# Expert-gate exponentials moved from the Scalar engine to a GPSIMD power, with new slots for the powers and for the gate values

A Trainium2 kernel in raw Bass, reviewed for correctness before it was run.

## The reference

~~~python
import math
import jax, jax.numpy as jnp
from jax import lax
import numpy as np
D_MODEL = 1024
BATCH = 1
SEQ = 256
DEPTH = 2
N_MIXERS = 3
N_ATTN_LAYERS = len(range(0, DEPTH, N_MIXERS))
N_CONV_LAYERS = len(range(1, DEPTH, N_MIXERS))
N_SGU_LAYERS = len(range(2, DEPTH, N_MIXERS))
ATTN_HEADS = 8
ATTN_HEAD_DIM = D_MODEL // (2 * ATTN_HEADS)
Q_BLOCK = 128
REL_BUCKETS = 32
REL_MAX_DIST = 128
CONV_WIDTH = 3
SGU_CHUNK = 128
SGU_GROUPS = 8
SGU_GROUP_DIM = D_MODEL // SGU_GROUPS
PEER_HEADS = 8
PEER_NKEYS = 128
PEER_EXPERTS = PEER_NKEYS * PEER_NKEYS
PEER_KEY_DIM = 256
PEER_HALF = PEER_KEY_DIM // 2
PEER_TOPK = 16
PEER_TOKEN_BLOCK = 128
EPS = 1e-6
kernel_name = "hybrid_diffattn_shortconv_gmlp_peer"
F32 = jnp.float32
def rmsnorm(x, g):
    xf = x.astype(F32)
    y = xf * lax.rsqrt(jnp.mean(xf * xf, axis=-1, keepdims=True) + EPS)
    return (y * g.astype(F32)).astype(x.dtype)
def rel_bucket(dist):
    n = jnp.maximum(dist, 0)
    max_exact = REL_BUCKETS // 2
    nf = jnp.maximum(n, 1).astype(F32)
    large = max_exact + (jnp.log(nf / max_exact) / math.log(REL_MAX_DIST / max_exact)
                         * (REL_BUCKETS - max_exact)).astype(jnp.int32)
    large = jnp.minimum(large, REL_BUCKETS - 1)
    return jnp.where(n < max_exact, n, large)
def lambda_init_fn(layer_idx):
    return 0.8 - 0.6 * math.exp(-0.3 * layer_idx)
def diff_attention(h, w_qkv, q_gain, k_gain, lam_q1, lam_k1, lam_q2, lam_k2, sub_gain, w_o,
                   rel_bias, lam_init):
    B, S, D = h.shape
    H, DH = ATTN_HEADS, ATTN_HEAD_DIM
    qkv = h @ w_qkv
    q = rmsnorm(qkv[..., :D].reshape(B, S, H, 2, DH), q_gain)
    k = rmsnorm(qkv[..., D:2 * D].reshape(B, S, H, 2, DH), k_gain)
    v = qkv[..., 2 * D:].reshape(B, S, H, 2 * DH)
    lam = (jnp.exp(jnp.sum(lam_q1.astype(F32) * lam_k1.astype(F32)))
           - jnp.exp(jnp.sum(lam_q2.astype(F32) * lam_k2.astype(F32))) + lam_init)
    scale = DH ** -0.5
    pos = jnp.arange(S, dtype=jnp.int32)
    outs = []
    for blk in range(S // Q_BLOCK):
        start = blk * Q_BLOCK
        end = start + Q_BLOCK
        dist = pos[start:end, None] - pos[None, :end]
        bias = jnp.transpose(rel_bias[rel_bucket(dist)], (2, 0, 1)).astype(F32)
        logits = (jnp.einsum('bqhmd,bkhmd->bhmqk', q[:, start:end], k[:, :end]).astype(F32) * scale
                  + bias[None, :, None])
        logits = jnp.where(dist >= 0, logits, -jnp.inf)
        p = jax.nn.softmax(logits, axis=-1)
        attn = (p[:, :, 0] - lam * p[:, :, 1]).astype(v.dtype)
        outs.append(jnp.einsum('bhqk,bkhe->bqhe', attn, v[:, :end]))
    o = jnp.concatenate(outs, axis=1)
    o = rmsnorm(o, sub_gain) * (1.0 - lam_init)
    return o.reshape(B, S, D) @ w_o
def short_conv(h, w_in, conv_w, w_out):
    D = h.shape[-1]
    bcx = h @ w_in
    b_gate, c_gate, xin = bcx[..., :D], bcx[..., D:2 * D], bcx[..., 2 * D:]
    z = c_gate * xin
    zc = lax.conv_general_dilated(z, conv_w[:, None, :].astype(z.dtype), window_strides=(1,),
                                  padding=[(CONV_WIDTH - 1, 0)],
                                  dimension_numbers=('NWC', 'WIO', 'NWC'),
                                  feature_group_count=D)
    return (b_gate * zc) @ w_out
def spatial_gating_mlp(h, w_in, v_gain, w_s, b_s, w_out):
    B, S, D = h.shape
    z = jax.nn.gelu(h @ w_in)
    u, v = z[..., :D], rmsnorm(z[..., D:], v_gain)
    v = v.reshape(B, S // SGU_CHUNK, SGU_CHUNK, SGU_GROUPS, SGU_GROUP_DIM)
    mask = jnp.tril(jnp.ones((SGU_CHUNK, SGU_CHUNK), dtype=bool))
    w = jnp.where(mask[None], w_s, 0.0).astype(v.dtype)
    sv = (jnp.einsum('gts,bnsgc->bntgc', w, v)
          + jnp.transpose(b_s, (1, 0))[None, None, :, :, None])
    return (u * sv.reshape(B, S, D)) @ w_out
def peer_ffn(h, w_q, sub_keys, u_tab, v_tab):
    B, S, D = h.shape
    T = B * S
    xt = h.reshape(T, D)
    q = (xt @ w_q).reshape(T, PEER_HEADS, 2, PEER_HALF)
    s = jnp.einsum('thpd,hpkd->thpk', q, sub_keys).astype(F32)
    s_top, i_top = lax.top_k(s, PEER_TOPK)
    cand = (s_top[:, :, 0, :, None] + s_top[:, :, 1, None, :]).reshape(T, PEER_HEADS, -1)
    cand_idx = (i_top[:, :, 0, :, None] * PEER_NKEYS + i_top[:, :, 1, None, :]).reshape(T, PEER_HEADS, -1)
    best, pos = lax.top_k(cand, PEER_TOPK)
    idx = jnp.take_along_axis(cand_idx, pos, axis=-1)
    gates = jax.nn.softmax(best, axis=-1)
    def expert_block(args):
        xb, ib, gb = args
        act = jnp.einsum('chkd,cd->chk', u_tab[ib], xb)
        act = (jax.nn.gelu(act.astype(F32)) * gb).astype(xb.dtype)
        return jnp.einsum('chk,chkd->cd', act, v_tab[ib])
    nb = T // PEER_TOKEN_BLOCK
    out = lax.map(expert_block, (xt.reshape(nb, PEER_TOKEN_BLOCK, D),
                                 idx.reshape(nb, PEER_TOKEN_BLOCK, PEER_HEADS, PEER_TOPK),
                                 gates.reshape(nb, PEER_TOKEN_BLOCK, PEER_HEADS, PEER_TOPK)))
    return out.reshape(B, S, D)
def setup_inputs(seed: int = 0) -> dict:
    key = jax.random.key(seed)
    ks = iter(jax.random.split(key, 32))
    D = D_MODEL
    NA, NC, NS = N_ATTN_LAYERS, N_CONV_LAYERS, N_SGU_LAYERS
    DH = ATTN_HEAD_DIM
    def nrm(shape, scale):
        return jax.random.normal(next(ks), shape, F32) * scale
    return {
        "x": nrm((BATCH, SEQ, D), 1.0),
        "rel_bias": nrm((REL_BUCKETS, ATTN_HEADS), 0.5),
        "norm_mix": 1.0 + nrm((DEPTH, D), 0.02),
        "norm_ffn": 1.0 + nrm((DEPTH, D), 0.02),
        "attn_w_qkv": nrm((NA, D, 3 * D), D ** -0.5),
        "attn_q_gain": 1.0 + nrm((NA, DH), 0.02),
        "attn_k_gain": 1.0 + nrm((NA, DH), 0.02),
        "attn_lam_q1": nrm((NA, DH), 0.1),
        "attn_lam_k1": nrm((NA, DH), 0.1),
        "attn_lam_q2": nrm((NA, DH), 0.1),
        "attn_lam_k2": nrm((NA, DH), 0.1),
        "attn_sub_gain": 1.0 + nrm((NA, 2 * DH), 0.02),
        "attn_w_o": nrm((NA, D, D), D ** -0.5),
        "conv_w_in": nrm((NC, D, 3 * D), D ** -0.5),
        "conv_w": nrm((NC, CONV_WIDTH, D), CONV_WIDTH ** -0.5),
        "conv_w_out": nrm((NC, D, D), D ** -0.5),
        "sgu_w_in": nrm((NS, D, 2 * D), D ** -0.5),
        "sgu_v_gain": 1.0 + nrm((NS, D), 0.02),
        "sgu_w_s": nrm((NS, SGU_GROUPS, SGU_CHUNK, SGU_CHUNK), SGU_CHUNK ** -0.5),
        "sgu_b_s": 1.0 + nrm((NS, SGU_GROUPS, SGU_CHUNK), 0.02),
        "sgu_w_out": nrm((NS, D, D), D ** -0.5),
        "peer_w_q": nrm((DEPTH, D, PEER_HEADS * PEER_KEY_DIM), D ** -0.5),
        "peer_keys": nrm((DEPTH, PEER_HEADS, 2, PEER_NKEYS, PEER_HALF), PEER_HALF ** -0.5),
        "peer_u": nrm((DEPTH, PEER_EXPERTS, D), D ** -0.5),
        "peer_v": nrm((DEPTH, PEER_EXPERTS, D), 0.25),
    }
def reference(x, rel_bias, norm_mix, norm_ffn,
              attn_w_qkv, attn_q_gain, attn_k_gain, attn_lam_q1, attn_lam_k1, attn_lam_q2,
              attn_lam_k2, attn_sub_gain, attn_w_o,
              conv_w_in, conv_w, conv_w_out,
              sgu_w_in, sgu_v_gain, sgu_w_s, sgu_b_s, sgu_w_out,
              peer_w_q, peer_keys, peer_u, peer_v):
    h = x
    for i in range(DEPTH):
        m, j = i % N_MIXERS, i // N_MIXERS
        hn = rmsnorm(h, norm_mix[i])
        if m == 0:
            y = diff_attention(hn, attn_w_qkv[j], attn_q_gain[j], attn_k_gain[j],
                               attn_lam_q1[j], attn_lam_k1[j], attn_lam_q2[j], attn_lam_k2[j],
                               attn_sub_gain[j], attn_w_o[j], rel_bias, lambda_init_fn(i))
        elif m == 1:
            y = short_conv(hn, conv_w_in[j], conv_w[j], conv_w_out[j])
        else:
            y = spatial_gating_mlp(hn, sgu_w_in[j], sgu_v_gain[j], sgu_w_s[j], sgu_b_s[j],
                                   sgu_w_out[j])
        h = h + y
        h = h + peer_ffn(rmsnorm(h, norm_ffn[i]), peer_w_q[i], peer_keys[i], peer_u[i], peer_v[i])
    return h
_drawn_inputs = setup_inputs
def setup_inputs(seed=0):
    import zlib
    import numpy as np
    out = dict(_drawn_inputs(seed))
    spreads = {}
    factors = {'attn_lam_q2': 2.799, 'attn_lam_k2': 5.201, 'attn_lam_k1': 2.87}
    for name, (base, spread) in spreads.items():
        noise = np.random.default_rng([zlib.crc32(name.encode()), seed]).standard_normal(out[name].shape)
        drawn = base * np.exp(spread * noise) if base else spread * noise
        out[name] = __import__('jax').numpy.asarray(drawn.astype(out[name].dtype))
    for name, factor in factors.items():
        out[name] = (out[name] * factor).astype(out[name].dtype)
    return out
~~~

## The kernel before

This version passed the check below.

Parts that the change does not touch are left out, as marked.

~~~python
import math
from contextlib import ExitStack
import numpy as np
import concourse.bass as bass
from concourse import mybir
F32 = mybir.dt.float32
U32 = mybir.dt.uint32
ALU = mybir.AluOpType
ACT = mybir.ActivationFunctionType
AX = mybir.AxisListType
P = 128
D = 1024
SEQ = 256
DEPTH = 2
KT = D // P
HEADS = 8
DH = 64
BUCKETS = 32
MAX_DIST = 128
PH = 8
TOPK = 16
NKEYS = 128
EXPERTS = NKEYS * NKEYS
SLOTS = PH * TOPK
RING = 8
SPLIT = 2
WINDOWS = DEPTH * (SEQ // P)
ALL = WINDOWS * SLOTS
CHUNK = 512
EPS = 1e-6
LAM_INIT = 0.8 - 0.6 * math.exp(-0.3 * 0)
LOW = -3.0e38
MASKED = -1.0e30
def bucket_of_distance():
# ... lines 35 to 37 left out
    nf = np.maximum(n, 1).astype(np.float32)
    large = exact + (np.log(nf / exact) / math.log(MAX_DIST / exact) * (BUCKETS - exact)).astype(np.int32)
    row = np.where(n < exact, n, np.minimum(large, BUCKETS - 1))
    return np.where(dist < 0, BUCKETS, row)
CONSTS = {}
# ... lines 43 to 45 left out
CONST_COLUMNS = sum(size for _, size in CONSTS.values())
def steady_of(n):
    start = (n - 1) * SLOTS
    return {name: start + at for name, at in AT[n].items()}
AT = (
# ... lines 51 to 56 left out
    dict(x=2, in2=6, in4=16, in3=26, in5=36, in0=46, in1=56, z0=25, z1=45, turn_z0=27, turn_z1=47, turn_g0=57, turn_g1=67,
         conv0=38, conv1=50, gain=67, times0=60, times1=69, out00=70, out10=75, out01=79, out11=83, h0=83, f0=85, h1=87, f1=89,
         scale=88, wq0=92, wq1=106, wq2=161, wq3=188),
    dict(x=2, in3=6, in5=15, in2=24, in4=42, in0=51, in1=69, z0=51, z1=25, turn_z0=53, turn_z1=27, turn_g0=62, turn_g1=80,
         conv0=61, conv1=31, gain=80, times0=68, times1=82, out00=77, out10=82, out01=87, out11=91, h0=91, f0=93, h1=95, f1=97,
         scale=96, wq0=98, wq1=108, wq2=132, wq3=156),
)
SECOND_HEAD = 0
FIRST_NORM = 8
LATE_RANK_PROJECT = {1: 0, 2: 34, 3: 59}
QUERY_ORDER = {1: (2, 3, 1, 0)}
RANK_AT = {(0, 3): 75, (1, 2): 133, (1, 3): 149}
HALF = KT // 2
RANK_PIECES = {(0, 1): 1.5, (0, 2): 1.5, (0, 3): 1.25, (1, 0): 2, (2, 0): 1.25, (2, 2): 1.15, (2, 3): 1.15, (3, 0): 1.5}
LATE_IN_PROJECT = {2: 9, 1: 17, 5: 26, 3: 43}
LATE_NORM = {2: 24, 1: 27, 3: 54}
SHARED = {(1, "in", 0), (1, "in", 4), (1, "in", 5), (1, "out", 0), (1, "wq", 0), (1, "wq", 1),
          (3, "in", 1), (3, "in", 2), (3, "in", 3), (3, "in", 5), (3, "out", 0), (3, "out", 1), (3, "wq", 1), (3, "wq", 2), (3, "wq", 3)}
PARTS = 2
DEEP = KT // PARTS
WARM = 3
def chunk_of(n, what, c):
    return QUERY_ORDER[n][c] if what == "wq" and n in QUERY_ORDER else c
def pieces(n, c):
    return RANK_PIECES.get((n, c), 1)
def ranked_at(n, c):
    if (n, c) in RANK_AT:
        return RANK_AT[n, c]
    return 13 + (steady_of(n)[f"wq{c}"] if n else LATE_RANK_PROJECT[c])
def gates_from(n, c):
    return int(15 / pieces(n, c)) + 1
class Pool:
    def __init__(self, banks, written, read):
        self.banks, self.written, self.read = banks, written, read
        self.number = {}
    def begin(self, key):
        self.number[key] = len(self.number)
    def bank(self, key):
        return self.banks[self.number[key] % 2]
    def read_sem(self, key):
        return self.read[self.number[key] % 2]
    def written_sem(self, key):
        return self.written[self.number[key] % 2]
    def times(self, key):
        return self.number[key] // 2
def along(sides, slot):
    for side in sides:
        while side["due"] is not None and side["due"] <= slot:
            side["due"] = next(side["steps"], None)
def begun(*steps):
    return [{"steps": s, "due": 0} for s in steps]
def build(nc, consts, x_rows, x_cols, bias_rows, ffn_rows, w_qkv, w_o, conv_w_in, conv_w_out, peer_w_q, peer_keys, peer_uv, out):
    with ExitStack() as ctx:
        def sb(name, shape, dt=F32):
            return ctx.enter_context(nc.sbuf_tensor(name, shape, dt))
        def psum(name):
            return ctx.enter_context(nc.psum_tensor(name, [P, 512], F32))
        def sem(name):
            return ctx.enter_context(nc.semaphore(name))
        h = sb("h", [P, 2, D])
        xf = sb("xf", [P, 2, D])
        xT = sb("xT", [P, KT, P])
        xT1 = xf[:, 1, :].rearrange("p (k t) -> p k t", k=KT)
# ... lines 120 to 125 left out
        qk_gain, sub_gain, taps = of_const("qk_gain"), of_const("sub_gain"), of_const("taps")
        lam4 = of_const("lam").rearrange("p (i d) -> p i d", i=4)
        ring = sb("ring", [P, RING, 2 * D])
        stream = sb("stream", [P, KT * CHUNK])
        kept = sb("kept", [P, 2, KT * CHUNK])
        work = sb("work", [P, 5 * D])
        rows, scratch, kept_work = work[:, 0:3 * D], work[:, 3 * D:], work[:, D:]
        rows1 = sb("rows1", [P, 2 * D])
        spare = sb("spare", [P, KT * CHUNK])
        vrows = spare[:, 0:2 * D].rearrange("p (b d) -> p b d", b=2)
        bias = spare[:, 2 * D:].rearrange("p (h k) -> p h k", h=HEADS)
        kT = sb("kT", [P, HEADS * SEQ + 16])
        qTa = sb("qTa", [P, HEADS, P])
        yT = qTa
        xTm = [xf[:, b, :].rearrange("p (k t) -> p k t", k=KT) for b in range(2)]
        ex = rows[:, D:3 * D].rearrange("p (i k) -> p i k", i=8)
        attn = scratch[:, 0:D].rearrange("p (i k) -> p i k", i=4)
        aT = scratch[:, D:2 * D].rearrange("p (b i q) -> p b i q", b=2, i=4)
        zT = kT[:, 0:KT * (P + 2)].rearrange("p (c t) -> p c t", c=KT)
        kTh = kT[:, 0:HEADS * SEQ].rearrange("p (b h t) -> p b h t", b=2, h=HEADS)
        qT = sb("qT", [P, 4, P])
        keysT = sb("keysT", [P, 2 * PH, NKEYS])
        score = sb("score", [P, 2, 4, NKEYS])
        pick = sb("pick", [P, 4 * TOPK, TOPK])
        cand = pick[:, 0:2 * TOPK, :].rearrange("p (j a) c -> p j a c", j=2)
        top = sb("top", [P, PH, TOPK])
        top_i = sb("top_i", [P, PH, TOPK], U32)
        top_f = sb("top_f", [P, PH, TOPK])
        kept_slice = sb("kept_slice", [P, CHUNK])
        best = sb("best", [P, PH, TOPK])
        best_e = sb("best_e", [P, 2, TOPK])
        best_s = sb("best_s", [P, 2])
        pos = sb("pos", [P, 2, TOPK], U32)
        pos2 = sb("pos2", [P, 2, 2, TOPK], U32)
        pos_f = sb("pos_f", [P, 2, 2, TOPK])
        row_f = sb("row_f", [P, 2, 2, TOPK])
        idx_f = sb("idx_f", [P, 2, TOPK])
        idx = sb("idx", [P, 2 * SLOTS], U32)
        gates = sb("gates", [P, 2 * SLOTS])
        idx_last = sb("idx_last", [P, 2, SPLIT], U32)
        stat = sb("stat", [P, 8])
        total = sb("total", [P, 1])
        root = sb("root", [P, 8])
        root_t = sb("root_t", [P, 8])
        scale_mix = sb("scale_mix", [P, WINDOWS])
        scale_ffn = sb("scale_ffn", [P, WINDOWS])
        mx = sb("mx", [P, 2, 8])
        sums = sb("sums", [P, 2, 8])
        lam_s = sb("lam_s", [P, 2])
        neg_lam = sb("neg_lam", [P, 1])
        gains = sb("gains", [P, 2])
        dots = sb("dots", [P, RING])
        gelu = sb("gelu", [P, RING])
        weight = sb("weight", [P, RING])
        diag = sb("diag", [P, RING, P])
        acc = [psum("acc0"), psum("acc1")]
        def pool_of(name, banks=None):
            return Pool(banks or [psum(f"{name}0"), psum(f"{name}1")], [sem(f"{name}_written{i}") for i in range(2)],
                        [sem(f"{name}_read{i}") for i in range(2)])
        pp, tt, ss, ff = pool_of("pp"), pool_of("tt"), pool_of("ss"), pool_of("ff", acc)
        x_in = [sem("x_in0"), sem("x_in1")]
        x_cols_in = [sem("x_cols_in0"), sem("x_cols_in1")]
        x_first_in = sem("x_first_in")
# ... lines 189 to 192 left out
        w_in = {place: sem(f"w_in{place}") for place in range(2, 11)}
        holes_in = sem("holes_in")
        slices_in = sem("slices_in")
        w_first_in = [sem(f"w_first_in{i}") for i in range(4)]
        w_second_in = sem("w_second_in")
        warm_ready = sem("warm_ready")
        part_in = [sem(f"part_in{i}") for i in range(PARTS)]
        part_used = sem("part_used")
        v_first_used = sem("v_first_used")
        x_scaled = sem("x_scaled")
        x1_scaled = sem("x1_scaled")
        f_column_copied = sem("f_column_copied")
        mix_scaled = sem("mix_scaled")
        ffn_scaled = sem("ffn_scaled")
        h_ready = sem("h_ready")
        h_finished = sem("h_finished")
        gains_made = sem("gains_made")
        lam_sum = sem("lam_sum")
        lam_exp = sem("lam_exp")
        q_normed = sem("q_normed")
        k_normed = sem("k_normed")
        logit_max = sem("logit_max")
        exps = sem("exps")
        attn_ready = sem("attn_ready")
        y_ready = sem("y_ready")
        yT_ready = sem("yT_ready")
        z_ready = sem("z_ready")
        score_used = sem("score_used")
        idx_ready = sem("idx_ready")
        best_ready = sem("best_ready")
        best_exp = sem("best_exp")
        uv_in = [sem(f"uv_in{i}") for i in range(RING)]
        v_last_in = [sem(f"v_last_in{i}") for i in range(SPLIT)]
        dot_done = sem("dot_done")
        gelu_done = sem("gelu_done")
        weight_ready = sem("weight_ready")
        diag_ready = sem("diag_ready")
        v_used = sem("v_used")
        acc_read = sem("acc_read")
        out_done = sem("out_done")
        dve_step = sem("dve_step")
        out_dram = out.rearrange("a (b p) d -> (a b) p d", p=P)
        uv_dram = peer_uv.rearrange("l e d -> (l e) d")
        half_dram = peer_uv.rearrange("l e (s d) -> (l e s) d", s=2)
        in_dram = [w_qkv[0], conv_w_in[0]]
        out_w_dram = [w_o[0], conv_w_out[0]]
        STREAM = 0
        places = {STREAM: stream[:, :], 6: spare[:, :], 7: kept[:, 0, :], 8: kept[:, 1, :], 9: kept_work, 10: ring[:, 6:8, :].rearrange("p r d -> p (r d)")}
        HOLES, SLICES = 11, 12
        later_keys = kT[:, HEADS * P:HEADS * SEQ]
        holes = [(yT[:, 0:4, :].rearrange("p k t -> p (k t)"), 0, 1), (yT[:, 4:KT, :].rearrange("p k t -> p (k t)"), 1, 1),
                 (later_keys, 2, 2), (rows1[:, CHUNK:4 * CHUNK], 4, 3), (vrows[:, 1, CHUNK:2 * CHUNK], 7, 1)]
        slices = [(rows1[:, CHUNK:4 * CHUNK], 0, 3), (kT[:, KT * (P + 2):KT * (P + 2) + 2 * CHUNK], 3, 2), (rows[:, CHUNK:2 * CHUNK], 5, 1),
                  (kept_slice[:, :], 6, 1), (score[:, 1, :, :].rearrange("p j k -> p (j k)"), 7, 1)]
        scattered = {place: [part[:, i * CHUNK:(i + 1) * CHUNK] for part, _, count in parts for i in range(count)]
                     for place, parts in ((HOLES, holes), (SLICES, slices))}
        for i in range(4):
            places[2 + i] = ring[:, 2 * i:2 * i + 2, :].rearrange("p r d -> p (r d)")
        loads = [(0, "in", 0, 4), (0, "in", 2, 5), (0, "in", 1, STREAM), (0, "in", 3, 3), (0, "in", 4, 2), (0, "in", 5, 7),
                 (0, "out", 0, 8), (0, "out", 1, STREAM), (0, "wq", 0, 5), (1, "in", 2, HOLES), (1, "in", 1, 9), (0, "wq", 1, STREAM)]
        loads += [(0, "wq", 2, STREAM), (1, "in", 3, 7), (0, "wq", 3, 7), (1, "out", 1, 6)]
        loads += [(2, "out", 1, 9), (2, "out", 0, 8), (2, "in", 2, 6), (1, "wq", 2, STREAM), (2, "in", 3, 7), (1, "wq", 3, STREAM),
                  (2, "in", 4, STREAM), (2, "in", 5, 10), (2, "in", 0, STREAM), (2, "in", 1, SLICES), (2, "wq", 0, STREAM), (2, "wq", 1, STREAM)]
# ... lines 256 to 260 left out
        FIRST_ROWS, LATER_ROWS = (2, 3, 6, 7, 4, 5, 0, 1), (2, 3, 4, 5, 0, 1)
        row_of = [FIRST_ROWS[s % RING] if s < SLOTS else LATER_ROWS[(s - SLOTS) % len(LATER_ROWS)] for s in range(ALL)]
        row_before = [max((r for r in range(s) if row_of[r] == row_of[s]), default=None) for s in range(ALL)]
        row_count = [row_of[:s + 1].count(row_of[s]) for s in range(ALL)]
# ... lines 265 to 306 left out
        def _(pe):
# ... lines 308 to 549 left out
            def add_expert(s):
                n, k = divmod(s, SLOTS)
                if s == 0:
                    copied(pe, ff, (1, "in", 0), (1, "in", 4))
# ... lines 554 to 557 left out
                for half in range(2):
                    if n and k == 0:
                        pe.wait_ge(acc_read, 2 * (n - 1) + half + 1)
                    mm = nc.tensor.matmul(acc[half][:, :], diag[:, s % RING, :], row[:, D + half * 512:D + (half + 1) * 512],
                                          start=(k == 0), stop=(k == SLOTS - 1))
                    if s == ALL - 1 and half == 0:
                        mm.then_inc(v_first_used, 1)
                mm.then_inc(v_used, 1)
            front()
            sides = begun(late(1), late_input(2), turn_late("q", 0), late_input(1), turn_late("k", 0), attention(0), late_input(5),
                          turn_late("q", 1), late(2), late_input(3), turn_late("k", 1), late(3), turn_mixed(0), attention(1), turn_mixed(1),
                          output(1), turn_output(1), *(experts(1, c) for c in range(4)))
            for n in (2, 3):
                sides += begun(gated_input(n), turn_gated(n), output(n), turn_output(n), *(experts(n, c) for c in range(4)))
            for s in range(ALL):
                if s > 1:
                    add_expert(s - 2)
                along(sides, s)
            add_expert(ALL - 2)
            add_expert(ALL - 1)
        @block.sync
        def _(sp):
# ... lines 580 to 617 left out
                if place == STREAM:
                    load_stream(n, what, c, held(n, what, c)[1], previous.get(place))
                elif place == HOLES:
                    load_holes(holes[2:], matrix_of(n, what, c))
                elif place == SLICES:
                    load_slices(matrix_of(n, what, c))
                elif (n, what, c) not in ((0, "in", 0), (0, "in", 2)):
                    if place == 9:
                        sp.wait_ge(y_ready, 2 if n == 1 else 4)
                    elif place in previous:
                        written(sp, pp, last_reader(*previous[place]))
                    elif place == 6:
                        sp.wait_ge(logit_max, 4)
                        written(sp, values_pool(1), (1, "values", 1))
                    elif place == 10:
                        sp.wait_ge(v_used, max(s for s in range(ALL) if row_of[s] in (6, 7)) + 1)
                    sp.dma_start(places[place], matrix_of(n, what, c)).then_inc(w_in[place], 16)
                if (n, what, c) == (0, "wq", 1):
                    written(sp, pp, (0, "out", 1))
                    load_holes(holes[0:2], matrix_of(1, "in", 2))
                previous[place] = n, what, c
            for b in range(2):
                for c in range(2 - b):
                    sp.wait_ge(h_finished, 2 * (2 + b) + c + 1)
                    sp.dma_start(out_dram[b][:, c * CHUNK:(c + 1) * CHUNK], h[:, b, c * CHUNK:(c + 1) * CHUNK]).then_inc(out_done, 16)
            sp.wait_ge(out_done, 64)
        @block.gpsimd
        def _(pool):
            pool.wait_ge(const_in, 16)
            pool.wait_ge(x_cols_in[1], 16)
            nc.gpsimd.tensor_tensor(xT1, xT1, gain_mix[:, 0:KT].unsqueeze(2).to_broadcast([P, KT, P]), ALU.mult).then_inc(x1_scaled, 1)
            for n in range(WINDOWS):
                for k in range(SLOTS):
                    s = n * SLOTS + k
                    if s < 2:
                        pool.wait_ge(idx_ready, s + 1)
                    elif s == TOPK // 2:
                        pool.wait_ge(idx_ready, 3)
                    elif k % TOPK == 0:
                        pool.wait_ge(idx_ready, s // TOPK + 3)
                    if s < RING:
                        if ring_at(s) < 2:
                            written(pool, ff, (1, "in", 4))
                        elif ring_at(s) < 4:
                            written(pool, pp, (0, "in", 3))
                        elif ring_at(s) < 6:
                            written(pool, ff, (1, "in", 0))
                        else:
                            written(pool, pp, (0, "wqb", 0))
                    else:
                        pool.wait_ge(v_used, row_before[s] + 1)
                    dst, landed, _ = slot(s)
                    at = s % (2 * SLOTS)
                    if s < ALL - SPLIT:
                        nc.gpsimd.indirect_dma_start(dst, None, uv_dram, bass.IndirectOffsetOnAxis(idx[:, at:at + 1], 0)).then_inc(landed, 16)
                    else:
                        last = s - ALL + SPLIT
                        nc.gpsimd.indirect_dma_start(dst[:, 0:D], None, half_dram, bass.IndirectOffsetOnAxis(idx_last[:, 0, last:last + 1], 0)).then_inc(landed, 16)
            for s in range(ALL - SPLIT, ALL):
                dst, _, _ = slot(s)
                last = s - ALL + SPLIT
                nc.gpsimd.indirect_dma_start(dst[:, D:], None, half_dram, bass.IndirectOffsetOnAxis(idx_last[:, 1, last:last + 1], 0)).then_inc(v_last_in[s - ALL], 16)
        @block.scalar
        def _(act):
            def copy(pool, key, dst, scale=1.0):
                written(act, pool, key)
                width = 1
                for size in dst.shape[1:]:
                    width *= size
                src = pool.bank(key)[:, 0:width]
                if len(dst.shape) == 3:
                    src = src.rearrange("p (a c) -> p a c", a=dst.shape[1])
                nc.scalar.activation(dst, src, ACT.Copy, scale=scale).then_inc(pool.read_sem(key), 1)
            def copy_scaled(key, dst, columns):
                written(act, tt, key)
                for j in range(4):
                    ins = nc.scalar.activation(dst[:, j, :], tt.bank(key)[:, j * P:(j + 1) * P], ACT.Copy, scale=columns[:, j:j + 1])
                    if j < 3 and key[0:2] == (0, "f"):
                        ins.then_inc(f_column_copied, 1)
                ins.then_inc(tt.read_sem(key), 1)
            def copy_in(pool, n, c):
                if n < 2:
                    dst = mixed_rows(n, c) if c < 4 else vrows[:, n, (c - 4) * CHUNK:(c - 3) * CHUNK]
                else:
                    dst = rows[:, 0:CHUNK]
                act.wait_ge(mix_scaled, n + 1)
                copy(pool, (n, "in", c), dst, scale_mix[:, n:n + 1])
            def copy_qk(n, what, c):
                if what == "q":
                    copy(tt, (n, "q", c), qTa[:, 4 * c:4 * c + 4, :], gains[:, 0:1])
# ... lines 708 to 733 left out
            def copy_scores(n, c, part="", js=range(2)):
# ... lines 735 to 742 left out
                nc.scalar.activation(score_of(n, c)[:, first:last, :], src, ACT.Copy).then_inc(ss.read_sem(key), 1)
            def exponential_gates(n, c, js=range(2)):
                act.wait_ge(best_ready, PH * n + 2 * c + js[-1] + 1)
                nc.scalar.activation(best_e[:, js[0]:js[-1] + 1, :], best_e[:, js[0]:js[-1] + 1, :], ACT.Exp).then_inc(best_exp, len(js))
            def front():
                act.dma_start(const[:, :], consts).then_inc(const_in, 16)
# ... lines 749 to 765 left out
                copy_qk(0, "q", 1)
                exponentials(0, 0, 0, 8)
                copy_qk(0, "k", 1)
                copy_in(pp, 0, 4)
                copy_attention(0, 0, 0)
                copy_values(0, 0)
                exponentials(0, 1, 0, 8)
                copy_y(0, 0)
                copy_in(pp, 0, 5)
                copy_attention(0, 1, 0)
                copy_values(0, 1)
                copy_y(0, 1)
                written(act, pp, (0, "in", 5))
                copy_f(0, 0)
                copy_f(0, 1)
                copy_queries(0, 0, "a", range(0, 1))
                copy_turned(0, 0, "a", range(0, 1))
                copy_scores(0, 0, "a", range(0, 1))
                copy_queries(0, 0, "b", range(1, 2))
                copy_turned(0, 0, "b", range(1, 2))
                copy_in(ff, 1, 0)
                copy_scores(0, 0, "b", range(1, 2))
                exponential_gates(0, 0, range(0, 1))
                copy_in(ff, 1, 4)
            def rank(n, c, at):
                yield at + 8
                copy_queries(n, c)
                yield at + 10
                copy_turned(n, c)
                yield at + 12
                copy_scores(n, c)
                yield ranked_at(n, c) + gates_from(n, c)
                exponential_gates(n, c)
            def second_head():
                yield SECOND_HEAD + 6
                exponential_gates(0, 0, range(1, 2))
            def late(c):
                yield from rank(0, c, LATE_RANK_PROJECT[c])
            def late_input(c):
                yield LATE_IN_PROJECT[c] + 8
                copy_in(pp, 1, c)
            def turn_late(what, c):
                yield steady_of(1)[f"{what}{c}"] + 1
                copy_qk(1, what, c)
            def attention(c):
                at = steady_of(1)
                for half in range(2):
                    yield at[f"exp{c}"] + 2 * half
                    exponentials(1, c, 4 * half, 4)
                for kb in range(2):
                    yield at[f"turn{c}"] + kb + 1
                    copy_attention(1, c, kb)
                yield at[f"values{c}"] + 1
                copy_values(1, c)
            def turn_mixed(c):
                yield steady_of(1)[f"y{c}"] + 1
                copy_y(1, c)
            def output(n):
                at = steady_of(n)
                for c in range(2):
                    yield at[f"f{c}"] + 1
                    copy_f(n, c)
            def new_gain(n):
                yield steady_of(n)["gain"]
# ... lines 830 to 841 left out
            def gated_input(n):
                at = steady_of(n)
                for c in range(2):
                    yield at["x"] + c + 1
                    if c == 0:
                        act.wait_ge(dot_done, SLOTS * (n - 1))
                    first = n // 2 * KT + 4 * c
                    copy_scaled((n, "x", c), xTm[n % 2][:, 4 * c:4 * c + 4, :], gain_mix[:, first:first + 4])
# ... lines 850 to 863 left out
            def weigh(s):
                r = s % RING
                at = s % (2 * SLOTS)
                act.wait_ge(dot_done, s + 1)
                nc.scalar.activation(gelu[:, r:r + 1], dots[:, r:r + 1], ACT.Gelu_apprx_tanh).then_inc(gelu_done, 1)
                act.wait_ge(gelu_done, s + 1)
                nc.scalar.activation(weight[:, r:r + 1], gelu[:, r:r + 1], ACT.Copy, scale=gates[:, at:at + 1]).then_inc(weight_ready, 1)
                act.wait_ge(weight_ready, s + 1)
                if s >= RING:
                    act.wait_ge(v_used, s - RING + 1)
                nc.scalar.activation(diag[:, r, :], ident, ACT.Copy, scale=weight[:, r:r + 1]).then_inc(diag_ready, 1)
            front()
            sides = begun(second_head(), late(1), late_input(2), turn_late("q", 0), late_input(1), turn_late("k", 0), attention(0),
                          late_input(5), turn_late("q", 1), late(2), late_input(3), turn_late("k", 1), new_gain(1), late(3), turn_mixed(0),
                          attention(1), turn_mixed(1), output(1), *(experts(1, c) for c in range(4)), new_keys())
            for n in (2, 3):
                sides += begun(gated_input(n), turn_gated(n), new_gain(n), output(n), *(experts(n, c) for c in range(4)))
            for s in range(ALL):
                weigh(s)
                along(sides, s)
            act.wait_ge(h_finished, 8)
            act.dma_start(out_dram[1][:, CHUNK:2 * CHUNK], h[:, 1, CHUNK:2 * CHUNK]).then_inc(out_done, 16)
        @block.vector
        def _(dve):
# ... lines 888 to 1041 left out
            def ranked(n, c, part="", js=range(2)):
# ... lines 1043 to 1074 left out
                link(nc.vector.scalar_tensor_tensor(out=idx_f[:, j0:j1, :], in0=row_f[:, j0:j1, 0, :], scalar=float(NKEYS), in1=row_f[:, j0:j1, 1, :],
                                                    op0=ALU.mult, op1=ALU.add))
                at = n % 2 * SLOTS + (2 * c + j0) * TOPK
                size = (j1 - j0) * TOPK
                link(nc.vector.tensor_scalar(idx[:, at:at + size], idx_f[:, j0:j1, :].rearrange("p j k -> p (j k)"),
                                             float(n // 2 * EXPERTS), None, ALU.add))
                if (n, c) == (WINDOWS - 1, 3):
                    for half in range(2):
                        link(nc.vector.tensor_scalar(idx_last[:, half, :], idx_f[:, 1, TOPK - SPLIT:TOPK], 2.0, float(2 * (n // 2) * EXPERTS + half),
                                                     ALU.mult, ALU.add))
                dve.sem_inc(idx_ready, j1 - j0)
                pair = best[:, 2 * c + j0:2 * c + j1, :]
                link(nc.vector.tensor_tensor(best_e[:, j0:j1, :], pair, pair[:, :, 0:1].to_broadcast([P, j1 - j0, TOPK]), ALU.subtract))
                dve.sem_inc(best_ready, j1 - j0)
            def first_head():
                half = TOPK // 2
# ... lines 1091 to 1115 left out
                first_indices(half, TOPK, 4)
                link(nc.vector.tensor_tensor(best_e[:, 0, :], best[:, 0, :], best[:, 0, 0:1].to_broadcast([P, TOPK]), ALU.subtract))
                dve.sem_inc(best_ready, 1)
            def first_indices(first, last, bits):
                span = 1 << bits
# ... lines 1121 to 1136 left out
            def gate_values(n, c, js=range(2)):
                j0, j1 = js[0], js[-1] + 1
                at = n % 2 * SLOTS + (2 * c + j0) * TOPK
                size = (j1 - j0) * TOPK
                dve.wait_ge(best_exp, PH * n + 2 * c + j1)
                link(nc.vector.tensor_reduce(best_s[:, j0:j1], best_e[:, j0:j1, :], AX.X, ALU.add))
                link(nc.vector.reciprocal(best_s[:, j0:j1], best_s[:, j0:j1]))
                g3 = gates[:, at:at + size].rearrange("p (h k) -> p h k", k=TOPK)
                link(nc.vector.tensor_tensor(g3, best_e[:, j0:j1, :], best_s[:, j0:j1].unsqueeze(2).to_broadcast([P, j1 - j0, TOPK]), ALU.mult))
            def paced(steps, at, per_slot):
                for i, _ in enumerate(steps):
# ... lines 1148 to 1165 left out
                for bank_no in range(4):
                    add_bias(0, bank_no)
                negative_max(0, 0)
                whole(norm_qk(pp, 0, 3))
                whole(difference(0, 0))
                for bank_no in range(4, 8):
                    add_bias(0, bank_no)
                negative_max(0, 1)
                whole(norm_values(0, 0))
                whole(difference(0, 1))
                whole(norm_values(0, 1))
                dve.wait_ge(x_in[1], 16)
                whole(scale_for_mixer(1))
                add_output(0, 0)
                add_output(0, 1)
                whole(scale_for_experts(0))
                expert_rows(0)
                first_head()
                gate_values(0, 0, range(0, 1))
            def first_norm():
                yield FIRST_NORM
                yield from paced(norm_qk(ff, 1, 0), FIRST_NORM, 1)
            def second_head():
                yield SECOND_HEAD
                yield from paced(ranked(0, 0, "b", range(1, 2)), SECOND_HEAD, 3)
                yield SECOND_HEAD + 7
                gate_values(0, 0, range(1, 2))
            def late(c):
                at = ranked_at(0, c)
                yield at
                yield from paced(ranked(0, c), at, pieces(0, c))
                yield at + gates_from(0, c) + 1
                gate_values(0, c)
            def late_input(c):
                at = LATE_NORM[c]
                yield at
                yield from paced(norm_qk(pp, 1, c), at, 1)
            def attention(c):
                at = steady_of(1)
                for i in range(4):
                    yield at[f"bias{c}"] + i
                    add_bias(1, 4 * c + i)
                yield at[f"max{c}"]
                negative_max(1, c)
                yield at[f"diff{c}"]
                yield from paced(difference(1, c), at[f"diff{c}"], 1)
                yield at[f"norm{c}"]
                yield from paced(norm_values(1, c), at[f"norm{c}"], 1)
            def output(n):
                at = steady_of(n)
                for c in range(2):
                    yield at[f"h{c}"]
                    add_output(n, c)
                yield at["scale"]
                yield from paced(scale_for_experts(n), at["scale"], 1)
                yield at["scale"] + 3
                expert_rows(n)
            def experts(n, c):
                at = ranked_at(n, c)
                yield at
                yield from paced(ranked(n, c), at, pieces(n, c))
                yield at + gates_from(n, c) + 1
                gate_values(n, c)
            def gated_input(n):
                at = steady_of(n)
                yield at["x"] + 4
                yield from paced(scale_for_mixer(n), at["x"] + 4, 1)
                yield at["x"] + 7
                if n == 2:
                    link(nc.vector.memset(zT[:, :, 0:2], 0.0))
                else:
                    link(nc.vector.tensor_copy(zT[:, :, 0:2], zT[:, :, P:P + 2]))
                for c in gated_order(n):
                    yield at[f"z{c}"]
                    copied(dve, pp, (n, "in", 2 + c))
                    key = (n, "in", 4 + c)
                    written(dve, pp, key)
                    part = rows[:, 0:CHUNK]
                    link(nc.vector.scalar_tensor_tensor(out=part, in0=pp.bank(key)[:, :], scalar=scale_mix[:, n:n + 1], in1=part,
                                                        op0=ALU.mult, op1=ALU.mult))
                    dve.sem_inc(pp.read_sem(key), 1)
                    dve.sem_inc(z_ready, 1)
            def convolve(n):
                at = steady_of(n)
                for c in gated_order(n):
                    for w in range(3):
                        yield at[f"conv{c}"] + w
                        if w == 0:
                            copied(dve, tt, (n, "z", c))
                        for k in range(4 * c, 4 * c + 4):
                            z = zT[:, k, w:w + P]
                            tap = taps[:, w * KT + k:w * KT + k + 1]
                            if w == 0:
# ... lines 1259 to 1270 left out
            def finish(n):
                b = n % 2
                yield SLOTS * (n + 1)
                if n == WINDOWS - 1:
                    dve.wait_ge(v_first_used, 1)
                else:
                    dve.wait_ge(v_used, SLOTS * (n + 1))
                for c in range(2):
                    if n == WINDOWS - 1 and c == 1:
                        dve.wait_ge(v_used, ALL)
                    hh = h[:, b, c * CHUNK:(c + 1) * CHUNK]
# ... lines 1282 to 1284 left out
            def dot(s):
                row, landed, count = slot(s)
                dve.wait_ge(landed, count)
                nc.vector.tensor_tensor_reduce(row[:, 0:D], row[:, 0:D], xf[:, s // SLOTS % 2, :], 1.0, 0.0, ALU.mult, ALU.add,
                                               dots[:, s % RING:s % RING + 1]).then_inc(dot_done, 1)
            front()
            sides = begun(*(finish(n) for n in range(WINDOWS - 1)))
            sides += begun(second_head(), first_norm(), late_input(2), late(1), late_input(1), attention(0), late(2), late_input(3), late(3), attention(1),
                           output(1), *(experts(1, c) for c in range(4)))
            for n in (2, 3):
                sides += begun(gated_input(n), convolve(n), output(n), *(experts(n, c) for c in range(4)))
            for s in range(ALL):
                dot(s)
                along(sides, s)
            whole(finish(3))
def in_chunks(matrix):
# ... lines 1301 to 1305 left out
def laid_out(inputs):
# ... lines 1307 to 1309 left out
    parts = dict(ident=np.eye(P, dtype=np.float32), iota=np.tile(np.arange(TOPK, dtype=np.float32), (P, 1)),
# ... lines 1311 to 1313 left out
                 lam=np.tile(np.concatenate([inputs[f"attn_lam_{name}"][0] for name in ("q1", "k1", "q2", "k2")]), (P, 1)))
    return dict(
# ... lines 1316 to 1319 left out
        conv_w_out=in_chunks(inputs["conv_w_out"]), peer_w_q=in_chunks(inputs["peer_w_q"]),
        peer_keys=inputs["peer_keys"].reshape(DEPTH, 2 * PH, NKEYS, P).transpose(0, 3, 1, 2).reshape(DEPTH, P, 2 * PH * NKEYS),
        peer_uv=np.concatenate([inputs["peer_u"], inputs["peer_v"]], axis=-1))
def kernel(**inputs):
# ... lines 1324 to 1327 left out
    for name, a in laid_out({name: np.asarray(a) for name, a in inputs.items()}).items():
        a = np.ascontiguousarray(a)
        arrays[f"in_{name}_dram"] = a
        args.append(nc.dram_tensor(f"in_{name}_dram", a.shape, mybir.dt.from_np(a.dtype), kind="ExternalInput").ap())
    out = nc.dram_tensor("out_0_dram", (1, SEQ, D), F32, kind="ExternalOutput").ap()
# ... lines 1333 to 1336 left out
~~~

## The change

The change takes the softmax exponentials of the expert gates off the Scalar engine, which is busy with the weights and diagonals of every expert slot. GPSIMD computes them as e raised to the shifted score, from a constant tile `euler`, between its gather issues. Only the first two heads keep the Scalar `Exp`. Because GPSIMD runs several slots ahead of the Vector engine, the powers are placed at `powers_at` and the Vector engine normalises the gates at `gates_at`, a few slots after the ranking ends.

~~~diff
--- before.py
+++ after.py
@@ -84,8 +84,13 @@
         return RANK_AT[n, c]
     return 13 + (steady_of(n)[f"wq{c}"] if n else LATE_RANK_PROJECT[c])
 def gates_from(n, c):
     return int(15 / pieces(n, c)) + 1
+def powers_at(n, c):
+    at = ranked_at(n, c) + gates_from(n, c)
+    return at + (RING - 1 if at < SLOTS else 5)
+def gates_at(n, c):
+    return ranked_at(n, c) + gates_from(n, c) + 4
 class Pool:
     def __init__(self, banks, written, read):
         self.banks, self.written, self.read = banks, written, read
         self.number = {}
@@ -153,8 +158,9 @@
         top_f = sb("top_f", [P, PH, TOPK])
         kept_slice = sb("kept_slice", [P, CHUNK])
         best = sb("best", [P, PH, TOPK])
         best_e = sb("best_e", [P, 2, TOPK])
+        euler = sb("euler", [P, TOPK])
         best_s = sb("best_s", [P, 2])
         pos = sb("pos", [P, 2, TOPK], U32)
         pos2 = sb("pos2", [P, 2, 2, TOPK], U32)
         pos_f = sb("pos_f", [P, 2, 2, TOPK])
@@ -220,8 +226,9 @@
         score_used = sem("score_used")
         idx_ready = sem("idx_ready")
         best_ready = sem("best_ready")
         best_exp = sem("best_exp")
+        euler_set = sem("euler_set")
         uv_in = [sem(f"uv_in{i}") for i in range(RING)]
         v_last_in = [sem(f"v_last_in{i}") for i in range(SPLIT)]
         dot_done = sem("dot_done")
         gelu_done = sem("gelu_done")
@@ -645,8 +652,16 @@
         def _(pool):
             pool.wait_ge(const_in, 16)
             pool.wait_ge(x_cols_in[1], 16)
             nc.gpsimd.tensor_tensor(xT1, xT1, gain_mix[:, 0:KT].unsqueeze(2).to_broadcast([P, KT, P]), ALU.mult).then_inc(x1_scaled, 1)
+            nc.gpsimd.memset(euler[:, :], math.e).then_inc(euler_set, 1)
+            pool.wait_ge(euler_set, 1)
+            def powers(n, c):
+                for j in range(2):
+                    yield powers_at(n, c) + j
+                    pool.wait_ge(best_ready, PH * n + 2 * c + 2)
+                    nc.gpsimd.tensor_tensor(best_e[:, j, :], euler[:, :], best_e[:, j, :], ALU.pow).then_inc(best_exp, 1)
+            sides = begun(*(powers(n, c) for n in range(WINDOWS) for c in range(4) if n or c))
             for n in range(WINDOWS):
                 for k in range(SLOTS):
                     s = n * SLOTS + k
                     if s < 2:
@@ -672,8 +687,9 @@
                         nc.gpsimd.indirect_dma_start(dst, None, uv_dram, bass.IndirectOffsetOnAxis(idx[:, at:at + 1], 0)).then_inc(landed, 16)
                     else:
                         last = s - ALL + SPLIT
                         nc.gpsimd.indirect_dma_start(dst[:, 0:D], None, half_dram, bass.IndirectOffsetOnAxis(idx_last[:, 0, last:last + 1], 0)).then_inc(landed, 16)
+                    along(sides, s)
             for s in range(ALL - SPLIT, ALL):
                 dst, _, _ = slot(s)
                 last = s - ALL + SPLIT
                 nc.gpsimd.indirect_dma_start(dst[:, D:], None, half_dram, bass.IndirectOffsetOnAxis(idx_last[:, 1, last:last + 1], 0)).then_inc(v_last_in[s - ALL], 16)
@@ -793,10 +809,8 @@
                 yield at + 10
                 copy_turned(n, c)
                 yield at + 12
                 copy_scores(n, c)
-                yield ranked_at(n, c) + gates_from(n, c)
-                exponential_gates(n, c)
             def second_head():
                 yield SECOND_HEAD + 6
                 exponential_gates(0, 0, range(1, 2))
             def late(c):
@@ -1193,9 +1207,9 @@
             def late(c):
                 at = ranked_at(0, c)
                 yield at
                 yield from paced(ranked(0, c), at, pieces(0, c))
-                yield at + gates_from(0, c) + 1
+                yield gates_at(0, c)
                 gate_values(0, c)
             def late_input(c):
                 at = LATE_NORM[c]
                 yield at
@@ -1223,9 +1237,9 @@
             def experts(n, c):
                 at = ranked_at(n, c)
                 yield at
                 yield from paced(ranked(n, c), at, pieces(n, c))
-                yield at + gates_from(n, c) + 1
+                yield gates_at(n, c)
                 gate_values(n, c)
             def gated_input(n):
                 at = steady_of(n)
                 yield at["x"] + 4
~~~

## The check

The check is the build for the chip, then a run in the instruction-level simulator with its race detector on. The run must end, and the outputs must be finite and agree with the reference within bounds. The ways it can end:

A. it passes
B. a data race: two accesses to the same memory (SBUF, PSUM or DRAM) that nothing orders, a PSUM bank conflict among them
C. a semaphore race: a wait that different increments can meet, or an increment or clear that is not ordered with a wait and can change what the wait sees
D. deadlock or hang: instructions wait on each other for ever, whether the build finds the cycle, the simulator stops, or the run times out
E. NaN or inf turns up in an output or on the way
F. wrong values: finite, but they differ from the reference by more than the check allows
G. a read of memory that was never written or still holds another tile's data, or an access out of bounds
H. the build refuses the kernel: no space, an operand or instruction that the hardware rules do not allow, or a check of the builder such as low-precision accumulation
I. the chip stops the program with an error

## The review, before the run

Let A = `ranked_at + gates_from`. The gate values move from slot A+1 to slot A+4. The powers come after the gathers of A+7 and A+8 when A < 128, and after A+5 and A+6 otherwise.

**`gates`, Vector writes and Scalar reads (least trust).** No semaphore belongs to `gates`. `weigh(s)` waits `act.wait_ge(dot_done, s + 1)` and then reads `gates[:, at:at + 1]`. The only protection is that `gate_values` stands before `dot(s)` in the Vector stream. The loop is `dot(s)` then `along(sides, s)`, so gates for a group whose first slot is F must be due at F-1 or earlier. F is 128n + 32c.

| group | A | `gates_at` | F |
|---|---|---|---|
| (0,1) | 13+11 = 24 | 28 | 32 |
| (0,2) | 47+11 = 58 | 62 | 64 |
| (0,3) | 75+13 = 88 | 92 | 96 |
| (1,2) | 133+16 = 149 | 153 | 192 |
| (1,3) | 149+16 = 165 | 169 | 224 |
| (2,0) | 233+13 = 246 | 250 | 256 |
| (2,1) | 247+16 = 263 | 267 | 288 |
| (2,2) | 302+14 = 316 | **320** | **320** |
| (2,3) | 329+14 = 343 | 347 | 352 |
| (3,0) | 367+11 = 378 | 382 | 384 |
| (3,1) | 377+16 = 393 | 397 | 416 |
| (3,2) | 401+16 = 417 | 421 | 448 |
| (3,3) | 425+16 = 441 | 445 | 480 |

Group (2,2) has `wq2=161`, so its query step is at 128+161 = 289 and its ranking starts at 302. `pieces` is 1.15, so `gates_from` is int(13.04)+1 = 14. The old due slot was 317, before `dot(320)`. The new one is 320, after `dot(320)`.

`dot(320)` raises `dot_done` to 321, which releases `weigh(320)`. That reads column 320 % 256 = 64. `gate_values(2, 2)` writes columns 64 to 95 only afterwards, once `best_exp` reaches 22.

The reverse order is missing too. The powers for (2,2) follow gathers 321 and 322, and gather 322 waits only for `v_used` 317. Nothing makes the Vector write wait for the Scalar read of slot 320. The read and the write are unordered both ways. In practice the read probably gets the window-0 gate left in that column.

Groups (1,0) and (1,1) depend on lines not shown and may have the same trouble.

**`best_e`.** Vector writes it, and Pool waits `best_ready` at 8n+2c+2 before each power. Each power adds one to `best_exp`, and `gate_values` waits for both. The next group's write follows `gate_values` in Vector order: (1,3) ranks from 149 and writes near 164, after the gates of (1,2) at 153. This is safe for the visible groups.

**`best_exp` counts.** Scalar gives 2 for group (0,0). Pool then gives 2 for each of the other 15 groups. Pool's first increment needs `best_ready` 4, which comes after the Vector wait for 2. No wait can be met by a foreign increment.

**Deadlock.** Vector stops at A+4. Pool needs gather A+8 with eight rows, or A+6 with six, and each has `row_before` A, so `v_used` A+1. That expert's dot was done four slots earlier. Gather 32 also needs `idx_ready` 5, already given by `ranked(0, 1)`. No cycle shows up in the visible schedule.

**`euler`.** It is written once, with `pool.wait_ge(euler_set, 1)` before any use. It costs 64 bytes per partition and one semaphore.

**Numerics.** Scores are shifted by the row maximum, so exponents are at most 0. e to that power lies in (0, 1], with no NaN. The in-place power uses the same element as input and output.

**Build.** `ALU.pow` in a GPSIMD `tensor_tensor` on SBUF operands is a small doubt that the code does not settle. No PSUM operand is involved.

A 5%, B 80%, C 1%, D 4%, E 1%, F 5%, G 1%, H 3%, I 0%.

Forecast: B

## The result

The version failed with a data race.

~~~text
RaceCondition: Single-core race (core 0)
WRITE(gates) without proper synchronization with prior op READ(gates) which is Activation instruction #1128, but this WRITE is only synchronized with Activation instructions through #1117.
Prior Instruction I-7485 : ACT Activation wait:S[gelu_done]>=321 out=[dt.float32@weight_set:[[8, 128], [1, 1]]] in=[dt.float32@gelu_set:[[8, 128], [1, 1]], 0, dt.float32@gates_set+64:[[256, 128], [1, 1]], 0] func=ActivationFunctionType.Copy  update:S[weight_ready]++1
Current Instruction I-11177 : DVE TensorTensor wait:S[dve_step]>=583 out=[dt.float32@gates_set+64:[[256, 128], [1, 32]]] in=[dt.float32@best_e_set:[[32, 128], [1, 32]], dt.float32@best_s_set:[[2, 128], [1, 2], [0, 16]]] op=AluOpType.mult  update:S[dve_step]++1
~~~

## The repair

A later version passed the same check. Against the failing version:

~~~diff
--- before.py
+++ after.py
@@ -50,30 +50,30 @@
 AT = (
     {},
     dict(q0=12, k0=28, q1=31, k1=58,
          logits0=30, bias0=31, max0=35, exp0=36, diff0=40, turn0=43, values0=47,
          logits1=60, bias1=61, max1=65, exp1=66, diff1=71, turn1=74, values1=78,
          norm0=58, norm1=80, gain=54, y0=62, y1=86, out00=72, out10=83, out01=88, out11=92, h0=92, f0=94, h1=96, f1=98, scale=97,
          wq0=98, wq1=106, wq2=114, wq3=122),
     dict(x=2, in2=6, in4=16, in3=26, in5=36, in0=46, in1=56, z0=25, z1=45, turn_z0=27, turn_z1=47, turn_g0=57, turn_g1=67,
          conv0=38, conv1=50, gain=67, times0=60, times1=69, out00=70, out10=75, out01=79, out11=83, h0=83, f0=85, h1=87, f1=89,
-         scale=88, wq0=92, wq1=106, wq2=161, wq3=188),
+         scale=88, wq0=92, wq1=106, wq2=160, wq3=188),
     dict(x=2, in3=6, in5=15, in2=24, in4=42, in0=51, in1=69, z0=51, z1=25, turn_z0=53, turn_z1=27, turn_g0=62, turn_g1=80,
          conv0=61, conv1=31, gain=80, times0=68, times1=82, out00=77, out10=82, out01=87, out11=91, h0=91, f0=93, h1=95, f1=97,
          scale=96, wq0=98, wq1=108, wq2=132, wq3=156),
 )
 SECOND_HEAD = 0
 FIRST_NORM = 8
 LATE_RANK_PROJECT = {1: 0, 2: 34, 3: 59}
 QUERY_ORDER = {1: (2, 3, 1, 0)}
 RANK_AT = {(0, 3): 75, (1, 2): 133, (1, 3): 149}
 HALF = KT // 2
-RANK_PIECES = {(0, 1): 1.5, (0, 2): 1.5, (0, 3): 1.25, (1, 0): 2, (2, 0): 1.25, (2, 2): 1.15, (2, 3): 1.15, (3, 0): 1.5}
+RANK_PIECES = {(0, 1): 1.5, (0, 2): 1.5, (0, 3): 1.25, (1, 0): 2, (2, 0): 1.25, (2, 2): 1.25, (2, 3): 1.15, (3, 0): 1.5}
 LATE_IN_PROJECT = {2: 9, 1: 17, 5: 26, 3: 43}
 LATE_NORM = {2: 24, 1: 27, 3: 54}
 SHARED = {(1, "in", 0), (1, "in", 4), (1, "in", 5), (1, "out", 0), (1, "wq", 0), (1, "wq", 1),
           (3, "in", 1), (3, "in", 2), (3, "in", 3), (3, "in", 5), (3, "out", 0), (3, "out", 1), (3, "wq", 1), (3, "wq", 2), (3, "wq", 3)}
 PARTS = 2
 DEEP = KT // PARTS
 WARM = 3
 def chunk_of(n, what, c):
     return QUERY_ORDER[n][c] if what == "wq" and n in QUERY_ORDER else c
@@ -83,19 +83,19 @@
     if (n, c) in RANK_AT:
         return RANK_AT[n, c]
     return 13 + (steady_of(n)[f"wq{c}"] if n else LATE_RANK_PROJECT[c])
 def gates_from(n, c):
     return int(15 / pieces(n, c)) + 1
 def powers_at(n, c):
     at = ranked_at(n, c) + gates_from(n, c)
     return at + (RING - 1 if at < SLOTS else 5)
 def gates_at(n, c):
-    return ranked_at(n, c) + gates_from(n, c) + 4
+    return ranked_at(n, c) + gates_from(n, c) + 5
 class Pool:
     def __init__(self, banks, written, read):
         self.banks, self.written, self.read = banks, written, read
         self.number = {}
     def begin(self, key):
         self.number[key] = len(self.number)
     def bank(self, key):
         return self.banks[self.number[key] % 2]
     def read_sem(self, key):
@@ -153,19 +153,19 @@
         score = sb("score", [P, 2, 4, NKEYS])
         pick = sb("pick", [P, 4 * TOPK, TOPK])
         cand = pick[:, 0:2 * TOPK, :].rearrange("p (j a) c -> p j a c", j=2)
         top = sb("top", [P, PH, TOPK])
         top_i = sb("top_i", [P, PH, TOPK], U32)
         top_f = sb("top_f", [P, PH, TOPK])
         kept_slice = sb("kept_slice", [P, CHUNK])
         best = sb("best", [P, PH, TOPK])
         best_e = sb("best_e", [P, 2, TOPK])
-        euler = sb("euler", [P, TOPK])
+        euler = sb("euler", [P, TOPK // 2])
         best_s = sb("best_s", [P, 2])
         pos = sb("pos", [P, 2, TOPK], U32)
         pos2 = sb("pos2", [P, 2, 2, TOPK], U32)
         pos_f = sb("pos_f", [P, 2, 2, TOPK])
         row_f = sb("row_f", [P, 2, 2, TOPK])
         idx_f = sb("idx_f", [P, 2, TOPK])
         idx = sb("idx", [P, 2 * SLOTS], U32)
         gates = sb("gates", [P, 2 * SLOTS])
         idx_last = sb("idx_last", [P, 2, SPLIT], U32)
@@ -650,22 +650,26 @@
             sp.wait_ge(out_done, 64)
         @block.gpsimd
         def _(pool):
             pool.wait_ge(const_in, 16)
             pool.wait_ge(x_cols_in[1], 16)
             nc.gpsimd.tensor_tensor(xT1, xT1, gain_mix[:, 0:KT].unsqueeze(2).to_broadcast([P, KT, P]), ALU.mult).then_inc(x1_scaled, 1)
             nc.gpsimd.memset(euler[:, :], math.e).then_inc(euler_set, 1)
             pool.wait_ge(euler_set, 1)
             def powers(n, c):
-                for j in range(2):
-                    yield powers_at(n, c) + j
+                half = TOPK // 2
+                for i in range(4):
+                    yield powers_at(n, c) + i
                     pool.wait_ge(best_ready, PH * n + 2 * c + 2)
-                    nc.gpsimd.tensor_tensor(best_e[:, j, :], euler[:, :], best_e[:, j, :], ALU.pow).then_inc(best_exp, 1)
+                    part = best_e[:, i // 2, i % 2 * half:(i % 2 + 1) * half]
+                    raised = nc.gpsimd.tensor_tensor(part, euler[:, :], part, ALU.pow)
+                    if i % 2:
+                        raised.then_inc(best_exp, 1)
             sides = begun(*(powers(n, c) for n in range(WINDOWS) for c in range(4) if n or c))
             for n in range(WINDOWS):
                 for k in range(SLOTS):
                     s = n * SLOTS + k
                     if s < 2:
                         pool.wait_ge(idx_ready, s + 1)
                     elif s == TOPK // 2:
                         pool.wait_ge(idx_ready, 3)
                     elif k % TOPK == 0:
@@ -1147,18 +1151,20 @@
                                                     in1=row_f[:, 0, 1, 0:count], op0=ALU.mult, op1=ALU.add))
                 later = max(first, 1)
                 link(nc.vector.tensor_copy(idx[:, later:last], idx_f[:, 0, later - first:count]))
                 dve.sem_inc(idx_ready, 1)
             def gate_values(n, c, js=range(2)):
                 j0, j1 = js[0], js[-1] + 1
                 at = n % 2 * SLOTS + (2 * c + j0) * TOPK
                 size = (j1 - j0) * TOPK
                 dve.wait_ge(best_exp, PH * n + 2 * c + j1)
+                if n >= 2:
+                    dve.wait_ge(weight_ready, (n - 2) * SLOTS + (2 * c + j1) * TOPK)
                 link(nc.vector.tensor_reduce(best_s[:, j0:j1], best_e[:, j0:j1, :], AX.X, ALU.add))
                 link(nc.vector.reciprocal(best_s[:, j0:j1], best_s[:, j0:j1]))
                 g3 = gates[:, at:at + size].rearrange("p (h k) -> p h k", k=TOPK)
                 link(nc.vector.tensor_tensor(g3, best_e[:, j0:j1, :], best_s[:, j0:j1].unsqueeze(2).to_broadcast([P, j1 - j0, TOPK]), ALU.mult))
             def paced(steps, at, per_slot):
                 for i, _ in enumerate(steps):
                     if int((i + 1) / per_slot) > int(i / per_slot):
                         yield at + int((i + 1) / per_slot)
             def front():
~~~

## Which parts matter

Each of these was run through the same check:

- only the part of the repair at lines 59 to 59 (from `scale=88, wq0=92, wq1=106, wq2=161, wq3=188),`) of the failing version: passed the check
- only the part of the repair at lines 70 to 70 (from `RANK_PIECES = {(0, 1): 1.5, (0, 2): 1.5, (0, 3): 1.25, (1, 0): 2, (2, `) of the failing version: passed the check
- only the part of the repair at lines 92 to 92 (from `return ranked_at(n, c) + gates_from(n, c) + 4`) of the failing version: failed with a data race, as before
- only the part of the repair at lines 162 to 162 (from `euler = sb("euler", [P, TOPK])`) of the failing version: was refused by the build ("AssertionError: tensor_tensor free size mismatch: AP[0] has 16 elements per partition, AP[1] has 8 elements per partition /   line 651, in build: @block.gpsimd /   line 691, in _: along(sides, s)")
- only the part of the repair at lines 659 to 662 (from `for j in range(2):`) of the failing version: was refused by the build ("AssertionError: tensor_tensor free size mismatch: AP[0] has 8 elements per partition, AP[1] has 16 elements per partition /   line 651, in build: @block.gpsimd /   line 695, in _: along(sides, s)")
- only the part of the repair at lines 1156 to 1156 (from `link(nc.vector.tensor_reduce(best_s[:, j0:j1], best_e[:, j0:j1, :], AX`) of the failing version: failed with a data race, as before

## Why

The fault is the new due slot of the gate values, `return ranked_at(n, c) + gates_from(n, c) + 4`. It is one slot too late for group (2,2).

`gates` has no semaphore of its own. `weigh(s)` waits on `dot_done` at s+1, computes the gelu, and reads `gates[:, at:at + 1]`. In the code shown, what orders the write by `gate_values` before that read is its place ahead of `dot(s)` in the Vector stream. The loop runs `dot(s)` and then `along(sides, s)`, so a group whose first slot is F must write at a due slot of F-1 or earlier.

For (2,2), F is 2·128 + 2·32 = 320.
- `wq2=161` puts the query step at 128+161 = 289, and ranking starts at 302.
- With 1.15 pieces, `gates_from` is int(13.04)+1 = 14, which gives 316.
- The earlier version added 1 and wrote at 317. The change adds 4 and writes at 320, after `dot(320)`.

The completion of `dot(320)` lifts `dot_done` to 321 and releases `weigh(320)`. Vector goes on to `gate_values(2, 2)`, which waits for `best_exp` at 22 and writes 32 columns from 64. Neither engine waits for the other.

The message agrees. The prior read waits `S[gelu_done]>=321`, so s is 320, and it reads `gates_set+64`, which is 320 % 256. The current write is the multiply into `gates_set+64` with 32 columns.

The runs of parts decide what cures it.
- `wq2=160` alone passed. Ranking starts at 301, and the write comes at 301+14+4 = 319.
- `(2, 2): 1.25` alone passed. `gates_from` becomes int(12)+1 = 13, and the write comes at 302+13+4 = 319.

Either one puts the write ahead of `dot(320)`, so the existing `dot_done` wait orders it before the read. This is a real cure, but it rests on slot arithmetic with no margin: 319 is the last allowed slot.

The other parts do not remove the race.
- `+ 5` alone failed. It moves the write to 321, the wrong way. In the full repair, both scheduling edits together give 301+13+5 = 319, so `+ 5` needs both.
- The `weight_ready` wait alone failed. For (2,2) it waits for (2-2)·128 + 6·16 = 96. That covers the window-0 readers of the same columns and not slot 320. The two single-line repairs passed without it, so the check did not need it for those schedules.
- The half-width `euler` and the four-piece powers are two halves of one edit. Each alone was refused for mismatched sizes, 16 against 8. They concern the granularity of the power and have no part in the race. The pair on its own was not run.

No other visible group crosses its boundary: (3,0) at 382 against 384 and (0,2) at 62 against 64 are the closest. The repair's context also shows `wq0=98` and `wq1=106` for window 1, which put (1,0) at 123 against 128 and (1,1) at 139 against 160.

The evidence does not settle which value slot 320 would have read in the simulator. The message does not name Activation #1117; counting three activations per slot back from #1128, the weight copy of slot 320, would make it the diagonal of slot 316 if no side work falls between.

## On a chip

It could do harm: if Scalar reads column 64 before Vector writes it, slot 320 weights its expert with the gate left there by slot 64 of window 0, a finite wrong value with no error. This rests on the code, which orders the two in neither direction, and on the Trainium skill ("Trainium Architecture — The Big Picture"), which says that engines run in parallel and synchronise only through semaphores; no chip run is shown.

## The review in hindsight

The review forecast the right letter and named the exact place. The deciding step was to turn the Vector loop order into a rule, "gates for a group whose first slot is F must be due at F-1 or earlier", and then to compute every visible group against it. Only (2,2) came out at 320 against 320. It also derived column 64 and the `dot_done` value 321, and both fit the instructions in the report.

It kept the deadlock and `best_e` suspicions apart from the fault and closed them for the schedule it could see. Its open remark on (1,0) and (1,1) was fair, since their `wq0` and `wq1` stood in lines left out of the version reviewed. The values seen later put both groups inside their limits.

## What to carry to other kernels

When a producer is ordered before its consumer only by its place in an engine's instruction stream, moving it by even a few slots can remove that order. Recompute the due slot of every group against the first consumer, and check whether the loop runs the side work before or after the instruction that releases the consumer. A wait on an older use of the same buffer does not order the write against the next read: here a wait for window 0's readers left the race on slot 320 in place.
